# S5 branch re-laid out so that odd group pairs swap their partition halves, from parameter load to output evacuation, with one input reload and a budget retune

A Trainium2 kernel in Tile, reviewed for correctness before it was run.

## The reference

~~~python
import math
import jax, jax.numpy as jnp
from jax import lax
import numpy as np
D_MODEL = 2048
BATCH = 1
SEQ = 256
DEPTH = 2
CHUNK = 64
Q_BLOCK = 128
D_MIX = D_MODEL
D_ATT = D_MIX // 2
D_SSM = D_MIX - D_ATT
N_HEADS = 8
HEAD_DV = D_ATT // N_HEADS
HEAD_DK = HEAD_DV // 2
SSM_GROUP = 16
N_GROUPS = D_SSM // SSM_GROUP
STATE = 64
N_BUCKETS = 32
MAX_DISTANCE = 128
EPS = 1e-6
NEG_INF = -1e30
D_IN = 4 * D_ATT + 2 * D_SSM
kernel_name = "hybrid_diffattn_s5_parallel_heads"
def lambda_init_fn(layer_idx):
    return 0.8 - 0.6 * math.exp(-0.3 * layer_idx)
def rmsnorm(x, g):
    xf = x.astype(jnp.float32)
    y = xf * lax.rsqrt(jnp.mean(xf * xf, axis=-1, keepdims=True) + EPS)
    return (y * g.astype(jnp.float32)).astype(x.dtype)
def t5_bucket(rel):
    half = N_BUCKETS // 2
    max_exact = half // 2
    n = jnp.abs(rel)
    nf = jnp.maximum(n, 1).astype(jnp.float32)
    large = max_exact + (jnp.log(nf / max_exact) / math.log(MAX_DISTANCE / max_exact)
                         * (half - max_exact)).astype(jnp.int32)
    large = jnp.minimum(large, half - 1)
    return jnp.where(rel > 0, half, 0) + jnp.where(n < max_exact, n, large)
def diff_attention(q, k, v, lam, rel_bias):
    bsz, seq = q.shape[0], q.shape[1]
    scale = HEAD_DK ** -0.5
    k_pos = jnp.arange(seq, dtype=jnp.int32)
    k_chunk = k_pos // CHUNK
    table = rel_bias.astype(jnp.float32)
    def one_block(i):
        start = i * Q_BLOCK
        qb = lax.dynamic_slice_in_dim(q, start, Q_BLOCK, axis=1)
        q_pos = start + jnp.arange(Q_BLOCK, dtype=jnp.int32)
        logits = jnp.einsum("bqhmd,bkhmd->bmhqk", qb, k).astype(jnp.float32) * scale
        bias = jnp.transpose(table[t5_bucket(k_pos[None, :] - q_pos[:, None])], (2, 0, 1))
        allowed = k_chunk[None, :] <= (q_pos // CHUNK)[:, None]
        logits = jnp.where(allowed, logits + bias, NEG_INF)
        p = jax.nn.softmax(logits, axis=-1)
        w = p[:, 0] - lam * p[:, 1]
        return jnp.einsum("bhqk,bkhd->bqhd", w.astype(v.dtype), v)
    out = lax.map(one_block, jnp.arange(seq // Q_BLOCK, dtype=jnp.int32))
    return jnp.transpose(out, (1, 0, 2, 3, 4)).reshape(bsz, seq, N_HEADS, HEAD_DV)
def _diag_linear_combine(e1, e2):
    a1r, a1i, b1r, b1i = e1
    a2r, a2i, b2r, b2i = e2
    ar = a2r * a1r - a2i * a1i
    ai = a2r * a1i + a2i * a1r
    br = a2r * b1r - a2i * b1i + b2r
    bi = a2r * b1i + a2i * b1r + b2i
    return (ar, ai, br, bi)
def s5_ssm(u, a_re, a_im, log_dt, b_re, b_im, c_re, c_im, d_skip):
    f32 = jnp.float32
    bsz, seq = u.shape[0], u.shape[1]
    uf = u.astype(f32)
    ug = uf.reshape(bsz, seq, N_GROUPS, SSM_GROUP)
    a_re = a_re.astype(f32)
    a_im = a_im.astype(f32)
    b_re = b_re.astype(f32)
    b_im = b_im.astype(f32)
    dt = jnp.exp(log_dt.astype(f32))[:, None]
    mag = jnp.exp(dt * a_re)
    ab_re = mag * jnp.cos(dt * a_im)
    ab_im = mag * jnp.sin(dt * a_im)
    den = a_re * a_re + a_im * a_im
    nr = ab_re - 1.0
    cf_re = (nr * a_re + ab_im * a_im) / den
    cf_im = (ab_im * a_re - nr * a_im) / den
    bb_re = cf_re[..., None] * b_re - cf_im[..., None] * b_im
    bb_im = cf_re[..., None] * b_im + cf_im[..., None] * b_re
    bu_re = jnp.einsum("gpc,bsgc->bsgp", bb_re, ug)
    bu_im = jnp.einsum("gpc,bsgc->bsgp", bb_im, ug)
    at_re = jnp.broadcast_to(ab_re, (1, seq, N_GROUPS, STATE))
    at_im = jnp.broadcast_to(ab_im, (1, seq, N_GROUPS, STATE))
    _, _, h_re, h_im = lax.associative_scan(
        _diag_linear_combine, (at_re, at_im, bu_re, bu_im), axis=1)
    y = (jnp.einsum("gcp,bsgp->bsgc", c_re.astype(f32), h_re)
         - jnp.einsum("gcp,bsgp->bsgc", c_im.astype(f32), h_im))
    return y.reshape(bsz, seq, D_SSM) + d_skip.astype(f32) * uf
def setup_inputs(seed: int = 0) -> dict:
    key = jax.random.key(seed)
    ks = jax.random.split(key, 20)
    f32 = jnp.float32
    nrm = lambda k, shape, s: jax.random.normal(k, shape, f32) * s
    x = jax.random.normal(ks[0], (BATCH, SEQ, D_MODEL), f32)
    rel_bias = nrm(ks[1], (N_BUCKETS, N_HEADS), 0.1)
    pre_norm_g = 1.0 + nrm(ks[2], (DEPTH, D_MODEL), 0.02)
    post_norm_g = 1.0 + nrm(ks[3], (DEPTH, D_MODEL), 0.02)
    w_in = nrm(ks[4], (DEPTH, D_MODEL, D_IN), D_MODEL ** -0.5)
    lambda_q1 = nrm(ks[5], (DEPTH, HEAD_DK), 0.1)
    lambda_k1 = nrm(ks[6], (DEPTH, HEAD_DK), 0.1)
    lambda_q2 = nrm(ks[7], (DEPTH, HEAD_DK), 0.1)
    lambda_k2 = nrm(ks[8], (DEPTH, HEAD_DK), 0.1)
    subln_g = 1.0 + nrm(ks[9], (DEPTH, HEAD_DV), 0.02)
    ssm_a_re = -0.5 + nrm(ks[10], (DEPTH, N_GROUPS, STATE), 0.01)
    ssm_a_im = (math.pi * jnp.arange(STATE, dtype=f32))[None, None, :] + nrm(ks[11], (DEPTH, N_GROUPS, STATE), 0.01)
    ssm_log_dt = jax.random.uniform(ks[12], (DEPTH, N_GROUPS), f32, math.log(1e-3), math.log(1e-1))
    ssm_b_re = nrm(ks[13], (DEPTH, N_GROUPS, STATE, SSM_GROUP), (2 * SSM_GROUP) ** -0.5)
    ssm_b_im = nrm(ks[14], (DEPTH, N_GROUPS, STATE, SSM_GROUP), (2 * SSM_GROUP) ** -0.5)
    ssm_c_re = nrm(ks[15], (DEPTH, N_GROUPS, SSM_GROUP, STATE), (2 * STATE) ** -0.5)
    ssm_c_im = nrm(ks[16], (DEPTH, N_GROUPS, SSM_GROUP, STATE), (2 * STATE) ** -0.5)
    ssm_d = nrm(ks[17], (DEPTH, D_SSM), 1.0)
    w_glu = nrm(ks[18], (DEPTH, D_SSM, 2 * D_SSM), D_SSM ** -0.5)
    w_out = nrm(ks[19], (DEPTH, D_MIX, D_MODEL), D_MIX ** -0.5)
    return {"x": x, "rel_bias": rel_bias, "pre_norm_g": pre_norm_g, "post_norm_g": post_norm_g,
            "w_in": w_in, "lambda_q1": lambda_q1, "lambda_k1": lambda_k1,
            "lambda_q2": lambda_q2, "lambda_k2": lambda_k2, "subln_g": subln_g,
            "ssm_a_re": ssm_a_re, "ssm_a_im": ssm_a_im, "ssm_log_dt": ssm_log_dt,
            "ssm_b_re": ssm_b_re, "ssm_b_im": ssm_b_im, "ssm_c_re": ssm_c_re,
            "ssm_c_im": ssm_c_im, "ssm_d": ssm_d, "w_glu": w_glu, "w_out": w_out}
def reference(x, rel_bias, pre_norm_g, post_norm_g, w_in, lambda_q1, lambda_k1,
              lambda_q2, lambda_k2, subln_g, ssm_a_re, ssm_a_im, ssm_log_dt,
              ssm_b_re, ssm_b_im, ssm_c_re, ssm_c_im, ssm_d, w_glu, w_out):
    bsz, seq = x.shape[0], x.shape[1]
    split_at = [D_ATT, 2 * D_ATT, 3 * D_ATT, 4 * D_ATT, 4 * D_ATT + D_SSM]
    for l in range(DEPTH):
        h = rmsnorm(x, pre_norm_g[l])
        proj = jnp.einsum("bsd,de->bse", h, w_in[l])
        q, k, v, z_att, u, z_ssm = jnp.split(proj, split_at, axis=-1)
        lam_init = lambda_init_fn(l)
        lam = (jnp.exp(jnp.sum(lambda_q1[l].astype(jnp.float32) * lambda_k1[l].astype(jnp.float32)))
               - jnp.exp(jnp.sum(lambda_q2[l].astype(jnp.float32) * lambda_k2[l].astype(jnp.float32)))
               + lam_init)
        q = q.reshape(bsz, seq, N_HEADS, 2, HEAD_DK)
        k = k.reshape(bsz, seq, N_HEADS, 2, HEAD_DK)
        v = v.reshape(bsz, seq, N_HEADS, HEAD_DV)
        o_att = diff_attention(q, k, v, lam, rel_bias)
        o_att = rmsnorm(o_att, subln_g[l]) * (1.0 - lam_init)
        o_att = o_att.reshape(bsz, seq, D_ATT) * jax.nn.silu(z_att)
        y = s5_ssm(u, ssm_a_re[l], ssm_a_im[l], ssm_log_dt[l], ssm_b_re[l], ssm_b_im[l],
                   ssm_c_re[l], ssm_c_im[l], ssm_d[l]).astype(x.dtype)
        g = jnp.einsum("bsc,ce->bse", jax.nn.gelu(y), w_glu[l])
        g_val, g_gate = jnp.split(g, 2, axis=-1)
        o_ssm = g_val * jax.nn.sigmoid(g_gate) * jax.nn.silu(z_ssm)
        mix = jnp.einsum("bsc,cd->bsd", jnp.concatenate([o_att, o_ssm], axis=-1), w_out[l])
        x = x + rmsnorm(mix, post_norm_g[l])
    return x
_drawn_inputs = setup_inputs
def setup_inputs(seed=0):
    import zlib
    import numpy as np
    out = dict(_drawn_inputs(seed))
    spreads = {}
    factors = {'subln_g': 2.802,
     'ssm_a_re': 8.0,
     'ssm_b_re': 3.039,
     'ssm_b_im': 3.097,
     'ssm_c_re': 3.063,
     'ssm_c_im': 3.01}
    for name, (base, spread) in spreads.items():
        noise = np.random.default_rng([zlib.crc32(name.encode()), seed]).standard_normal(out[name].shape)
        drawn = base * np.exp(spread * noise) if base else spread * noise
        out[name] = __import__('jax').numpy.asarray(drawn.astype(out[name].dtype))
    for name, factor in factors.items():
        out[name] = (out[name] * factor).astype(out[name].dtype)
    return out
~~~

## The kernel before

This version passed the check below.

Parts that the change does not touch are left out, as marked.

~~~python
import math
from collections import deque
from contextlib import ExitStack
import concourse.bass as bass
import concourse.tile as tile
from concourse import mybir
from concourse._compat import with_exitstack
from concourse.masks import make_identity
F32 = mybir.dt.float32
F32R = mybir.dt.float32r
I32 = mybir.dt.int32
AF = mybir.ActivationFunctionType
ALU = mybir.AluOpType
AX = mybir.AxisListType
DEPTH = 2
D = 2048
HEADS = 8
NPAIR = 32
EPS = 1e-6
NK = 3.0 / 16.0
DK = math.sqrt(D)
NEG = -1e30
MAGIC = 12582912.0
SC = 70
# ... lines 25 to 27 left out
TB = 38
PG = 1
CAP = 1500.0
RES = 0.0
SA = 51
SD = 2
SB = (75, 65)
SE = (2, 2)
PB = (80, 79)
PD = (1, 1)
F0 = 7
EB = 400
W3 = 4
WB = 1
LT = 6
LB = 2
SX = 144
NA = 2
TPS = ([(0, 1024), (1024, 1024)], [(0, 512), (512, 768), (1280, 768)])
WY = 2
UB = 1500
YS = (3, 3)
GELU_C = math.sqrt(2.0 / math.pi)
BUCKET_STARTS = [0, 1, 2, 3, 4, 5, 6, 7, 8, 12, 16, 23, 32, 46, 64, 91]
COL = {"q": 0, "k": 1024, "v": 2048, "za": 3072, "u": 4096, "zs": 5120}
@with_exitstack
def hybrid_trunk(ctx: ExitStack, tc, x, rel_bias, pre_norm_g, post_norm_g, w_in, lambda_q1, lambda_k1,
# ... lines 55 to 57 left out
    V, A, P, G, SY = nc.vector, nc.scalar, nc.tensor, nc.gpsimd, nc.sync
    cp = ctx.enter_context(tc.tile_pool(name="cp", bufs=1))
    rp = ctx.enter_context(tc.tile_pool(name="rp", bufs=1))
    wp = ctx.enter_context(tc.tile_pool(name="wp", bufs=5))
    sp = ctx.enter_context(tc.tile_pool(name="sp", bufs=3))
    tp = ctx.enter_context(tc.tile_pool(name="tp", bufs=3))
    t5 = ctx.enter_context(tc.tile_pool(name="t5", bufs=2))
    ty = ctx.enter_context(tc.tile_pool(name="ty", bufs=1))
    scp = ctx.enter_context(tc.tile_pool(name="sc", bufs=1))
    st = ctx.enter_context(tc.tile_pool(name="st", bufs=2))
    pa = ctx.enter_context(tc.tile_pool(name="pa", bufs=4, space=bass.MemoryType.PSUM))
    pb = ctx.enter_context(tc.tile_pool(name="pb", bufs=4, space=bass.MemoryType.PSUM))
    dp = ctx.enter_context(tc.tile_pool(name="dp", bufs=1, space=bass.MemoryType.DRAM))
    def R(i, name, dt=F32):
        return rp.tile([128, 2048], dt, tag=f"r{i}", name=name)
    def side(name):
        return pb.tile([128, 512], F32, tag="side", name=name)
    def acc(name):
        return pa.tile([128, 512], F32, tag="acc", name=name)
    def tmp(name):
        return tp.tile([128, 256], F32, tag="tmp", name=name)
    def tmp5(name):
        return t5.tile([128, 512], F32, tag="tmp5", name=name)
# ... lines 81 to 85 left out
    def cost(o):
# ... lines 87 to 90 left out
        return 68 + n / 0.96
    def mm4(o, l, r, start, stop):
        n, m = r.shape[-1], l.shape[-1]
        pload[0] += max(4 * n, 512) / 2.4 / (128 // max(m, 32)) * (1.0 if m > 64 else 1.7)
        mm(o, l, r, start, stop)
    def mm(o, l, r, start, stop):
        P.matmul(o, lhsT=l, rhs=r, start=start, stop=stop, skip_group_check=True)
    def tt(o, a, b, op):
# ... lines 99 to 113 left out
    ident = cp.tile([128, 128], F32, name="ident")
    ones = cp.tile([128, 128], F32, name="ones")
    eye16 = cp.tile([128, 16], F32, name="eye16")
    bias = cp.tile([128, HEADS, 256], F32, name="bias")
    prm = cp.tile([128, 50], F32, name="prm")
    apow = cp.tile([128, 2, 64, 4], F32, name="apow")
    a4s = cp.tile([128, 2, 64], F32, name="a4s")
    cf = cp.tile([128, 2, 64], F32, name="cf")
    nlam = cp.tile([128, 2], F32, name="nlam")
    rbc = cp.tile([128, 256], F32, name="rbc")
    rst = cp.tile([128, 2, 2], F32, name="rst")
    ssx = cp.tile([128, 2, 5], F32, name="ssx")
    sso = cp.tile([128, 2, 5], F32, name="sso")
    t0t = cp.tile([128, 8, 64], F32, name="t0t")
    kt = cp.tile([128, 4, 2, 64], F32, name="kt")
    tabs = dp.tile([128, 3072], F32, name="tabs")
    tab = dp.tile([8, 384], F32, name="tab")
    uds = dp.tile([128, 2048], F32, name="uds")
    xsave = dp.tile([256, D], F32, name="xsave")
# ... lines 133 to 148 left out
    NCH = len(chunks)
    LAYER = NCH // DEPTH
    raw = {}
    split = {}
    def emit_dma(hs):
# ... lines 154 to 157 left out
        t = wp.tile([128, 1024], F32, tag="raw", name="raw")
# ... lines 159 to 177 left out
        else:
            SY.dma_start(out=tv, in_=src)
    weave = deque()
    late = {}
    urgent = deque()
    def fill(budget, force=False):
        while (budget > 0 and weave) or (urgent and (force or budget > 0)):
            if urgent:
# ... lines 186 to 195 left out
    def emit_hi(hs, halves=False):
# ... lines 197 to 202 left out
        elif hs == 2 * LAYER - LB:
            hold = rp.tile([128, 2048], F32R, tag="U", name="hold")
            hi = hold[:, 0:1024]
            late[hs] = hold[:, 1024:2048]
        else:
            hi = sp.tile([128, 1024], F32R, tag="hi", name="hi")
        for p in range(1 + halves):
            c = slice(512 * p, 512 * p + 512) if halves else slice(0, 1024)
            act(hi[:, c], raw[hs][:, c], AF.Copy)
        split[hs] = (hi, None)
    def emit_lo(hs, budget, halves=False):
        if hs >= 2 * NCH:
            return
        src, hi = raw.pop(hs), split[hs][0]
        lo = late[hs] if hs in late else sp.tile([128, 1024], F32R, tag="lo", name="lo")
        hf = hi.bitcast(F32)
        if (weave and budget > 0) or urgent:
            budget = UB if urgent else budget
            fill(budget / 3)
            for p in range(2):
                c = slice(512 * p, 512 * p + 512)
                tt(lo[:, c], src[:, c], hf[:, c], ALU.subtract)
                fill(budget / 3)
        elif halves:
            for p in range(2):
                c = slice(512 * p, 512 * p + 512)
                tt(lo[:, c], src[:, c], hf[:, c], ALU.subtract)
        else:
            tt(lo, src, hf, ALU.subtract)
        split[hs] = (hi, lo)
    def newton_ops(o, v, n, i=0):
        y = st.tile([128, n], F32, tag=f"nwy{n}{i}", name="nwy")
        h = st.tile([128, n], F32, tag=f"nwh{n}{i}", name="nwh")
# ... lines 236 to 247 left out
    S = {}
# ... lines 249 to 266 left out
    def run_second():
        room = 4
        again = True
        while again:
            again = False
            for g in list(gens):
                if waiting.get(g, 9) <= room:
# ... lines 274 to 279 left out
    def load_params():
        pt = R(7, "pt")
        SY.dma_start(out=pt[0:32, 0:128], in_=pre_norm_g.rearrange("l (k p) -> (l k) p", p=128))
        bt = R(8, "bt0")
        G.dma_start(out=pt[0:64, 128:256], in_=ssm_a_re.rearrange("l (m g) p -> (l m) (g p)", g=2))
# ... lines 285 to 289 left out
        G.dma_start(out=bt[16:18, 1408:1536], in_=subln_g)
        for i, v in enumerate((lambda_q1, lambda_k1, lambda_q2, lambda_k2)):
            G.dma_start(out=bt[0:2, 512 + 64 * i:576 + 64 * i], in_=v)
        S["pt"], S["bt0"] = pt, bt
    def params_gen():
# ... lines 295 to 300 left out
        ps = side("psp")
        tpose(ps[:, 0:128], pt[:, 128:256], ident)
        tpose(ps[:, 128:192], pt[0:64, 384:512], ident[0:64, 0:64])
        mm4(ps[0:8, 192:512], bt[0:32, 384:392], bt[0:32, 0:320], True, True)
        ps2 = side("psp2")
        mm4(ps2[0:8, 0:64], bt[0:32, 384:392], bt[0:32, 320:384], True, True)
        tpose(ps2[:, 64:82], bt[0:18, 1408:1536], ident[0:18, 0:18])
        w = pt[:, 512:].rearrange("p (a c) -> p a c", c=64)
        names = {}
        def T(nm):
            names.setdefault(nm, len(names))
            return w[:, names[nm]]
        act(T("ar"), ps[:, 0:64], AF.Copy)
        act(T("ai"), ps[:, 64:128], AF.Copy)
        act(T("ld"), ps[:, 128:192], AF.Copy)
        act(bt[0:8, 1024:1344], ps[0:8, 192:512], AF.Copy)
        act(bt[0:8, 1344:1408], ps2[0:8, 0:64], AF.Copy)
        act(prm[:, 32:50], ps2[:, 64:82], AF.Copy)
        weave.append(params_ops(T, bt))
        SY.dma_start(out=tab, in_=bt[0:8, 1024:1408])
        yield from until("lam")
        yield 1
        psl = side("psl")
        mm4(psl[:, 0:2], ones[0:2], bt[0:2, 1796:1798], True, True)
        for l in range(2):
            ts(nlam[:, l:l + 1], psl[:, l:l + 1], -(0.8 - 0.6 * math.exp(-0.3 * l)), None, ALU.add)
        S["params"] = True
        while cur[0] < TB:
            yield
        SY.dma_start(out=tabs, in_=tab.rearrange("h r -> (h r)").unsqueeze(0).to_broadcast([128, 3072]))
        for _ in range(8):
            yield
        SY.dma_start(out=bias, in_=bass.AP(tensor=tabs.tensor, offset=tabs.offset + 127,
                                          ap=[[3071, 128], [384, 8], [1, 256]]))
        G.memset(bias[0:64, :, 192:256], NEG)
# ... lines 336 to 343 left out
    def params_ops(T, bt):
        def exp_ops(o, xin):
# ... lines 346 to 356 left out
            yield stt(o, q, 1.0, t, ALU.add, ALU.mult)
        yield from exp_ops(T("dt"), T("ld"))
        yield mul(T("xr"), T("dt"), T("ar"))
        yield mul(T("th"), T("dt"), T("ai"))
        def trig_ops():
            t, n, r, x2, s, c = T("tt"), T("tn"), T("tr"), T("x2"), T("sn"), T("cs")
            yield ts(t, T("th"), 1.0 / (2 * math.pi), MAGIC, ALU.mult, ALU.add)
            yield ts(n, t, MAGIC, None, ALU.subtract)
            yield stt(r, n, -6.28125, T("th"), ALU.mult, ALU.add)
# ... lines 366 to 389 left out
        def cf_ops():
            yield ts(T("nr"), pr[0], 1.0, None, ALU.subtract)
            yield mul(T("den"), T("ar"), T("ar"))
            yield mul(T("d2"), T("ai"), T("ai"))
            yield tt(T("den"), T("den"), T("d2"), ALU.add)
            V.reciprocal(out=T("den"), in_=T("den"))
            yield cost(T("den"))
            for o, p, q, op in ((0, T("nr"), pi[0], ALU.add), (1, pi[0], T("nr"), ALU.subtract)):
                yield mul(T("d2"), p, T("ar"))
                yield mul(T("d3"), q, T("ai"))
                yield tt(T("d2"), T("d2"), T("d3"), op)
                yield mul(cf[:, o], T("d2"), T("den"))
# ... lines 402 to 420 left out
        yield tt(bt[0:2, 1794:1795], le[:, 1:2], le[:, 0:1], ALU.subtract)
        yield ts(bt[0:2, 1796:1798], ident[0:2, 0:2], bt[0:2, 1794:1795], None, ALU.mult)
        S["lam"] = True
    def prep_gen(l, slots):
        K = f"{l}"
        cslot, wslots, gslots = slots
        bt = R(2, "bt")
        cn = R(cslot, "cn")
        cm = R(4, "cm")
        G.memset(cm, 0.0)
        bv = bt[:, 0:1024].rearrange("p (a m c) -> p a m c", a=2, m=NPAIR)
        for a, src in enumerate((ssm_b_re, ssm_b_im)):
            SY.dma_start(out=bv[:, a], in_=src[l].rearrange("(m g) p c -> (g p) m c", g=2))
        cd = cn.rearrange("p (a b d q) -> p a b d q", a=2, b=8, d=2)
        for a, src in enumerate((ssm_c_re, ssm_c_im)):
            for d in range(2):
                SY.dma_start(out=cd[:, a, :, d], in_=src[l].rearrange("(b g) c p -> (g c) b p", g=8))
        for _ in range(4 if l else 6):
            yield
        cv = cn.rearrange("p (a b q) -> p a b q", a=2, b=8)
        cmv = cm.rearrange("p (m a q) -> p m a q", m=NPAIR, a=2)
        ccv = bt[:, 1024:2048].rearrange("p (a m c) -> p a m c", a=2, m=NPAIR)
        for a in range(2):
            for hb in range(2):
                yield 1
                ps = side("psc")
                for j in range(4):
                    tpose(ps[:, 128 * j:128 * j + 128], cv[:, a, 4 * hb + j], ident)
                yield
                psv = ps.rearrange("p (m g c) -> p m g c", g=2, c=16)
                for d in range(2):
                    rows = slice(64 * d, 64 * d + 64)
                    act(cmv[rows, 16 * hb:16 * hb + 16, a, 16 * d:16 * d + 16], psv[rows, :, d], AF.Copy,
                        scale=1.0 if a == 0 else -1.0)
                    act(ccv[rows, a, 16 * hb:16 * hb + 16], psv[rows, :, d], AF.Copy)
        yield from until("pw")
        while l and not S["zfree"]:
            yield
        if l == 0:
            zb = rp.tile([128, 4096], F32, tag="big", name="zb")
            zt = [zb[:, 0:2048], zb[:, 2048:4096]]
        else:
            zt = [R(5, "z0"), R(6, "z1")]
        tcn = R(cslot, "ztmp")
        weave.append(z_ops(l, bv, zt, tcn))
        if l:
            weave.append(g_ops(l, ccv, tcn, gslots))
        yield from until("z" + K)
        yield 1
        ps = side("pst")
        zv = [z.rearrange("p (a m q) -> p a m q", a=2, m=16) for z in zt]
        for b in range(8):
            for a in range(2):
                for q in range(4):
                    m = 4 * b + q
                    mm4(ps[32 * q:32 * q + 32, 64 * b:64 * b + 64], cmv[:, m, a], zv[m // 16][:, a, m % 16],
                       a == 0, a == 1)
        yield
        act(t0t, ps.rearrange("p (b q) -> p b q", b=8), AF.Copy)
        yield
        dd = tcn[:, 896:1024].rearrange("p (b c) -> p b c", b=8)
# ... lines 482 to 486 left out
        else:
            weave.append(g_ops(l, ccv, tcn, gslots))
        wi = []
        while l and not S["wfree"]:
            yield
        nb = 1 if l else 2
        for b0 in range(0, 8, nb):
            if b0 % 4 == 0:
                wi.append(R(wslots[b0 // 4], "wi"))
            yield nb
            pss = [side("psw") for _ in range(nb)]
            for b, ps in zip(range(b0, b0 + nb), pss):
                for pp in range(2):
                    m = 4 * b + 2 * pp
                    for a in range(2):
                        tpose(ps[:, 128 * (2 * pp + a):128 * (2 * pp + a) + 128],
                              zt[m // 16][:, 1024 * a + 64 * (m % 16):1024 * a + 64 * (m % 16) + 128], ident)
            yield
            for b, ps in zip(range(b0, b0 + nb), pss):
                psv = ps.rearrange("p (h a g q) -> p h a g q", h=2, a=2, g=2)
                wv = wi[b // 4].rearrange("p (b h r a q) -> p b h r a q", b=4, h=2, r=2, a=2)[:, b % 4]
                for r in range(2):
                    for g in range(2):
                        act(wv[64 * g:64 * g + 64, :, r], psv[64 * r:64 * r + 64, :, :, g], AF.Copy)
            if l and b0 == WB - 1:
                for _ in range(WY):
                    yield
        S["wi" + K] = [w.rearrange("p (b i q) -> p b i q", b=4, i=8) for w in wi]
        yield
    def z_ops(l, bv, zt, tcn):
        cfl = [cf[:, a, 32 * l:32 * l + 32] for a in range(2)]
        apl = [apow[:, a, 32 * l:32 * l + 32, :] for a in range(2)]
        for hf in range(2):
            zv = zt[hf].rearrange("p (a m e c) -> p a m e c", a=2, m=16, e=4)
            zl = zv[:, :, :, 3]
            ms = slice(16 * hf, 16 * hf + 16)
            br, bi = bv[:, 0, ms], bv[:, 1, ms]
            cr = cfl[0][:, ms].unsqueeze(2).to_broadcast([128, 16, 16])
            ci = cfl[1][:, ms].unsqueeze(2).to_broadcast([128, 16, 16])
# ... lines 526 to 541 left out
        S[f"z{l}"] = True
    def g_ops(l, ccv, tcn, gslots):
        while f"cmfree{l}" not in S:
            yield 100
        apl = [apow[:, a, 32 * l:32 * l + 32, :] for a in range(2)]
        gs = []
        for hf in range(2):
            gc = R(gslots[hf], "gc")
            gv = gc.rearrange("p (m a e c) -> p m a e c", m=16, a=2, e=4)
            ms = slice(16 * hf, 16 * hf + 16)
            cc = [ccv[:, a, ms].unsqueeze(2).to_broadcast([128, 16, 4, 16]) for a in range(2)]
            ap = [apl[a][:, ms].unsqueeze(3).to_broadcast([128, 16, 4, 16]) for a in range(2)]
            tg = tcn[:, 1024:2048].rearrange("p (m e c) -> p m e c", e=4, c=16)
# ... lines 555 to 563 left out
    def build(l, m):
        xt = S["xt"]
        pss = [side("psx")]
        pss.append(side("psx") if m == 0 else pss[0])
        for t in range(2):
            for i in range(2):
                k = 2 * m + i
                tpose(pss[i][:, 256 * i + 128 * t:256 * i + 128 * t + 128], xt[t][:, 128 * k:128 * k + 128], ident)
        for i in range(2):
            k = 2 * m + i
            act(S["hthi"][:, k], pss[i][:, 256 * i:256 * i + 256], AF.Copy, scale=pre_g[l][:, k:k + 1])
        for i in range(2):
            k = 2 * m + i
            stt(S["htlo"][:, k], pss[i][:, 256 * i:256 * i + 256], pre_g[l][:, k:k + 1],
                S["hthi"].bitcast(F32)[:, k], ALU.mult, ALU.subtract)
    def rstd_gen(l):
        xt = S["xt"]
        for n in range(4):
            for t in range(2):
                j = tmp5("junk")
                act(j, xt[t][:, 512 * n:512 * n + 512], AF.Square, accum_out=ssx[:, t, n:n + 1])
            yield
        dg = tmp("dg")
        def ops():
            v = st.tile([128, 2], F32, tag="nv", name="nv")
# ... lines 589 to 599 left out
        ps = side("psr")
        mm4(ps[:, 0:256], ones, dg, True, True)
        act(rbc, ps[:, 0:256], AF.Copy)
        S[f"rbc{l}"] = True
        yield
    def u_store(b0):
        cut = lambda t: t.rearrange("p (m b c) -> p m (b c)", m=4, b=8)[:, :, 64 * b0:64 * b0 + 256]
        SY.dma_start(out=cut(uds), in_=cut(S["u"]))
    def u_load(b0):
        src = uds.rearrange("(q g n) (m r) -> g m n q r", q=4, g=2, m=4)
        dst = S["U"].rearrange("p (q b) c -> p q (b c)", q=4)
        c = slice(64 * b0, 64 * b0 + 256)
        for g in range(2):
            for m in range(4):
                r = 64 * g + 16 * m
                SY.dma_start(out=dst[r:r + 16, :, c], in_=src[g, m, :, :, c])
    def toep_gen(l):
        S["t0"] = R(0, "t0").rearrange("p (j k i q c) -> p j k i q c", j=4, k=2, i=4, q=4)
        G.memset(S["t0"], 0.0)
        yield from until(f"cmfree{l}")
        yield 1
        ps = side("psu")
        for j in range(4):
            tpose(ps[:, 128 * j:128 * j + 128], t0t[:, 2 * j:2 * j + 2].rearrange("p k c -> p (k c)"), ident)
        yield
        for g in range(2):
            act(kt[:, :, g].rearrange("p j (q c) -> p j q c", q=4),
                ps.rearrange("p (j q g c) -> p j q g c", j=4, q=4, g=2)[:, :, :, g], AF.Copy)
        tv = S["t0"].rearrange("p j k i q c -> p j k i (q c)")
        yield
        for i in range(4):
            yield
            for g in range(2):
                for k in range(2):
                    SY.dma_start(out=tv[64 * g:64 * g + 16 * i + 16, :, k, i], in_=kt[64 * k + 48 - 16 * i:64 * k + 64, :, g])
        yield
    def s_gen(l):
        yield from until(f"wi{l}")
        H = rp.tile([128, 2, NPAIR, 64], F32, tag="big", name="H")
        S["H"] = H
        G.memset(H[:, :, :, 0:1], 0.0)
        U = S["U"]
        for b0 in range(0, 8, 2):
            while b0 >= 4 and not S["u2"]:
                yield
            yield 2
            pss = [side("pss") for _ in range(2)]
            for b, ps in zip((b0, b0 + 1), pss):
                wi = S[f"wi{l}"][b // 4]
                for q in range(4):
                    for a in range(2):
                        for g in range(2):
                            rows = slice(64 * g, 64 * g + 64)
                            c = 256 * a + 64 * q
                            mm4(ps[rows, c:c + 64], wi[rows, b % 4, 2 * q + a], U[rows, 8 * q + b], True, True)
            yield
            for b, ps in zip((b0, b0 + 1), pss):
                psv = ps.rearrange("p (a q c) -> p a q c", a=2, q=4)
                act(H[:, :, 4 * b:4 * b + 4, 1:64], psv[:, :, :, 0:63], AF.Copy)
        yield
        weave.append(scan_ops(l))
    def scan_ops(l):
        H = S["H"]
        ar = apow[:, 0, 32 * l:32 * l + 32, 3].unsqueeze(1).to_broadcast([128, 2, 32])
        ai = a4s[:, :, 32 * l:32 * l + 32]
        for s in range(2, 64):
            t1 = scp.tile([128, 2, 32], F32, tag="sc1", name="sc1")
            t2 = scp.tile([128, 2, 32], F32, tag="sc2", name="sc2")
            yield mul(t1, H[:, :, :, s - 1], ar) + SC
            yield mul(t2, H[:, ::-1, :, s - 1], ai)
            yield tt(t1, t1, H[:, :, :, s], ALU.add) + SC
            yield tt(H[:, :, :, s], t1, t2, ALU.add) + SC
        S[f"h{l}"] = True
    def y_gen(l, j):
        H, U = S["H"], S["U"]
# ... lines 675 to 678 left out
        yield 2
        py = [side("psy"), side("psz")]
        for q in range(4):
            for a in range(3):
                for k in range(2):
                    b = 2 * j + k
                    for g in range(2):
                        rows = slice(64 * g, 64 * g + 64)
                        po = py[g][64 * k:64 * k + 64, 64 * q:64 * q + 64]
                        if a < 2:
                            mm(po, H[rows, a, 4 * b + q], gc[rows, k, q, a], a == 0, False)
                        else:
                            mm(po, U[rows, 8 * q + b], S["t0"][rows, j, k, :, q], False, True)
                        pload[0] += 45
        S[f"ym{l}{j}"] = True
        yield
        yt = ty.tile([128, 1024], F32, tag="y", name="y")
        y, sq = yt[:, 0:512], yt[:, 512:1024]
        for g in range(2):
            pv = py[g][:, 0:256].rearrange("p (q i c) -> p i q c", q=4, i=4)
            cut = lambda t: t.rearrange("p (i q g c) -> p i q g c", q=4, i=4, g=2)[:, :, :, g]
            act(cut(y), pv, AF.Copy)
            act(cut(sq), pv, AF.Square, scale=math.sqrt(0.044715))
        stt(sq, sq, 1.0, y, ALU.add, ALU.mult)
        yield
        act(sq, sq, AF.Tanh, scale=GELU_C)
        stt(y, sq, 1.0, y, ALU.add, ALU.mult)
        if j == 0:
            yield from until(f"w{l}7")
            S["ghi"], S["glo"] = R(5, "ghi", F32R), R(6, "glo", F32R)
        S[f"yt{l}{j}"] = True
        yield
        yield 1
        pg = side("psg")
        for i in range(4):
# ... lines 714 to 716 left out
        lv = S["glo"].rearrange("p (b c i) -> p i b c", b=8, i=4)[:, :, 2 * j:2 * j + 2]
        yv = pg.rearrange("p (i b c) -> p i b c", i=4, b=2)
        act(hv, yv, AF.Copy)
        tt(lv, yv, hv.bitcast(F32), ALU.subtract)
        S[f"y{l}{j}"] = True
    BLK = (slice(256, 384), slice(0, 256))
    def soft_gen(l, h):
        q, k = S["q"], S["k"]
        if h == 0:
            S["att"] = R(2, "att")
            S["as"] = st.tile([128, 3, 16], F32, tag="as", name="as")
# ... lines 728 to 732 left out
        for o, t in ((0, 1), (256, 0)):
            n = 128 * t + 128
            for m in range(2):
                rows = slice(64 * m, 64 * m + 64)
                mm4(lg[m][:, o:o + n], q[rows, 256 * h + 128 * t:256 * h + 128 * t + 128], k[rows, 256 * h:256 * h + n], True, True)
        yield
        mx = st.tile([128, 4], F32, tag="mx", name="mx")
        sm = st.tile([128, 4], F32, tag="sm", name="sm")
        for m, p in enumerate((w_, e_)):
            for b, bb in enumerate((slice(128, 256), slice(0, 256))):
                V.tensor_tensor_reduce(out=p[:, BLK[b]], in0=lg[m][:, BLK[b]], in1=bias[:, h, bb], op0=ALU.add,
                                       op1=ALU.min, scale=-1.0, scalar=3e38, accum_out=mx[:, 2 * m + b:2 * m + b + 1])
                cost(p[:, BLK[b]])
        for m, p in enumerate((w_, e_)):
            for b in range(2):
                j = 2 * m + b
                act(p[:, BLK[b]], p[:, BLK[b]], AF.Exp, scale=-1.0, bias=mx[:, j:j + 1], accum_out=sm[:, j:j + 1])
        yield
        rc = s1[:, 0:2, 2 * h:2 * h + 2]
        V.reciprocal(out=rc, in_=sm.rearrange("p (m b) -> p m b", m=2))
        load[0] += 72
        cc = st.tile([128, 2], F32, tag="cc", name="cc")
# ... lines 755 to 758 left out
    def pv_gen(l, h):
# ... lines 760 to 767 left out
        wt = scp.tile([128, 384], F32, tag="wt", name="wt")
        act(wt, ps[:, 0:384], AF.Copy)
        yield 1
        po = side("po")
        vv = v.rearrange("p (t c) -> p t c", t=2)[:, :, 128 * h:128 * h + 128]
        mm4(po[:, 0:128], wt[:, 256:384], vv[:, 0], True, True)
        mm4(po[:, 128:256], wt[:, 0:128], vv[:, 0], True, False)
        mm4(po[:, 128:256], wt[:, 128:256], vv[:, 1], False, True)
        yield
        for b in range(2):
            j = tmp("junk")
            act(j[:, 0:128], po[:, 128 * b:128 * b + 128], AF.Square, accum_out=s1[:, 2, 2 * h + b:2 * h + b + 1])
        zv = za.rearrange("p (t c) -> p t c", t=2)[:, :, 128 * h:128 * h + 128]
        mul(zv, zv, po[:, 0:256].rearrange("p (t c) -> p t c", t=2))
        S[f"att{l}{h}"] = True
        if h % 4 == 3:
            w = slice(2 * (h - 3), 2 * (h - 3) + 8)
            sc = st.tile([128, 8], F32, tag=f"scal{h // 4}", name="scal")
            lam_init = 0.8 - 0.6 * math.exp(-0.3 * l)
            def ops():
                a = st.tile([128, 8], F32, tag="a8", name="a8")
# ... lines 789 to 798 left out
    def attfin_gen(l, h):
# ... lines 800 to 802 left out
        for t in range(2):
            c = slice(1024 * t + 128 * h, 1024 * t + 128 * h + 128)
            act(za[:, c], za[:, c], AF.Copy, scale=sc[:, 2 * (h % 4) + t:2 * (h % 4) + t + 1])
        yield
        yield 1
# ... lines 808 to 810 left out
        yield
        act(S["mxhi"][:, h], ps[:, 0:256], AF.Copy, scale=subg[l])
        stt(S["mxlo"][:, h], ps[:, 0:256], subg[l], S["mxhi"].bitcast(F32)[:, h], ALU.mult, ALU.subtract)
        yield
    def evac(l, seg, b, ac):
        if seg in ("U4", "u"):
            yield from until(f"rbc{l}")
            for j, a in enumerate(ac):
                bb = j if seg == "U4" else b
                o = S["u"].rearrange("p (m b c) -> p b c m", m=4, b=8)[:, bb]
# ... lines 821 to 824 left out
        elif seg == "v":
            for t in range(2):
                c0 = 1024 * t + 512 * (b // 4)
                act(S["v"][:, c0:c0 + 512], ac[t], AF.Copy, scale=rst[:, 0, t:t + 1])
        elif seg in ("za", "zs"):
            th = []
            for t in range(2):
                th.append(tmp5("th"))
                act(th[t], ac[t], AF.Tanh, scale=rst[:, 1, t:t + 1])
            yield
            for t in range(2):
# ... lines 836 to 875 left out
    def main(hs, only=None):
# ... lines 877 to 879 left out
        if seg == "U4":
# ... lines 881 to 884 left out
            def one(kk, j):
# ... lines 886 to 889 left out
                mm(o, hv[:, kk, c], S["htlo"][:, k], False, False)
                mm(o, lv[:, kk, c], S["hthi"][:, k], False, k == 15)
            if b == 3 and h == 1:
                for j in range(4):
# ... lines 894 to 900 left out
        elif seg in ("u", "q", "k"):
# ... lines 902 to 906 left out
            for kk in range(8):
                k = 8 * h + kk
                mm(o, hv[:, kk], S["hthi"][:, k], k == 0, False)
                mm(o, hv[:, kk], S["htlo"][:, k], False, False)
                mm(o, lv[:, kk], S["hthi"][:, k], False, k == 15)
            done = h == 1
        else:
# ... lines 914 to 925 left out
            if only is not None:
                done = False
                order = ((0, only), (1, only))
            else:
                order = ((0, 0), (1, 0), (0, 1), (1, 1)) if done else ((0, 0), (0, 1), (1, 0), (1, 1))
            for kk, t in order:
                k = 4 * (b % nb) + 2 * h + kk
                o = S["acc"][t]
                c = slice(128 * t, 128 * t + 128)
                mm(o, ah[:, k, c], hv[:, kk], k == 0, False)
                mm(o, ah[:, k, c], lv[:, kk], False, False)
                mm(o, al[:, k, c], hv[:, kk], False, k == kl)
        if done:
            S["done"] = evac(l, seg, b, S["acc"])
    def norm_ops(t):
        v = st.tile([128, 1], F32, tag=f"nv{t}", name="nv")
# ... lines 942 to 944 left out
    def rowend(t):
        j = tmp5("junk")
        act(j, S["acc"][t], AF.Square, accum_out=sso[:, t, 3:4])
        act(S["mg"][:, t, 1536:2048], S["acc"][t], AF.Copy, scale=-NK * DK)
        for _ in norm_ops(t):
            pass
# ... lines 951 to 953 left out
    def add_ops(l, t, pieces, store):
        xt, mg = S["xt"], S["mg"]
        for c0, n in pieces:
            c = slice(c0, c0 + n)
            stt(xt[t][:, c], mg[:, t, c], S["rs2"][:, t:t + 1], xt[t][:, c], ALU.mult, ALU.add)
            if store:
                dst = out[0] if l == DEPTH - 1 else xsave
                SY.dma_start(out=dst[128 * t:128 * t + 128, c], in_=xt[t][:, c])
            yield
    def residual(l, c0, n):
# ... lines 964 to 966 left out
    def hooks(l, s):
# ... lines 968 to 979 left out
        if s == 96:
            S["mxhi"] = rp.tile([128, 16, 256], F32R, tag="hthi", name="mxhi")
            S["mxlo"] = rp.tile([128, 16, 256], F32R, tag="htlo", name="mxlo")
        if s == 104:
            S["pg"] = R(7, "pg")
            SY.dma_start(out=S["pg"], in_=post_norm_g[l].unsqueeze(0).to_broadcast([128, D]))
        if s == 112:
            S["mg"] = rp.tile([128, 2, D], F32, tag="big", name="mg")
# ... lines 988 to 990 left out
        if s == 124:
            S["xt"] = [R(0, "xt0"), R(1, "xt1")]
            for t in range(2):
                src = x[0] if l == 0 else xsave
                SY.dma_start(out=S["xt"][t], in_=src[128 * t:128 * t + 128])
        if s == 11:
            S["U"] = rp.tile([128, NPAIR, 64], F32, tag="U", name="U")
# ... lines 998 to 1013 left out
        for j in range(4):
            if s == Y0[l] + YS[l] * j:
                at(cur[0], y_gen(l, j))
        for h in range(8):
            if s == 96 + h:
                at(cur[0], attfin_gen(l, h))
    def warm(n):
        w = acc("warm")
        for _ in range(n):
            mm(w[:, 0:128], ones, ones, True, True)
    cur = [0]
    BUDS = (2250.0, 2200.0)
    BUDL = 2100.0
    with tc.manual_schedule():
        V.memset(ones, 1.0)
        make_identity(nc, ident)
        V.memset(ssx[:, :, 4:5], EPS * D)
        V.memset(sso[:, :, 4:5], EPS * D)
        S["xt"] = [R(0, "xt0"), R(1, "xt1")]
        def load_x(n):
            for t in range(2):
                SY.dma_start(out=S["xt"][t][:, 512 * n:512 * n + 512], in_=x[0, 128 * t:128 * t + 128, 512 * n:512 * n + 512])
        act(cf[:, 0, 0:2], ones[:, 0:2], AF.Tanh)
        load_params()
        load_x(0)
# ... lines 1039 to 1048 left out
        P.transpose(ps[:, 0:32], S["pt"][0:32, 0:128], ident[0:32, 0:32])
        act(prm[:, 0:32], ps[:, 0:32], AF.Copy)
        warm(W1)
        at(PG, params_gen())
# ... lines 1053 to 1055 left out
        for hs in range(2 * NCH):
# ... lines 1057 to 1060 left out
            if s == 0:
# ... lines 1062 to 1065 left out
                if l:
                    S["rs2"] = st.tile([128, 2], F32, tag="rs2", name="rs2")
                    rowend(0)
                    for _ in add_ops(l - 1, 0, [(0, 512)], False):
                        pass
                    for q in range(hs - LB, hs):
                        main(q, 1)
                S["hthi"] = rp.tile([128, 16, 256], F32R, tag="hthi", name="hthi")
                S["htlo"] = rp.tile([128, 16, 256], F32R, tag="htlo", name="htlo")
                if l:
# ... lines 1076 to 1079 left out
                    rowend(1)
                    for _ in add_ops(l - 1, 1, [(0, 256), (256, 256)], False):
                        pass
                build(l, 0)
# ... lines 1084 to 1087 left out
                if l:
                    for t in range(2):
                        SY.dma_start(out=xsave[128 * t:128 * t + 128, 0:512], in_=S["xt"][t][:, 0:512])
                    residual(l - 1, 512, 256)
                else:
# ... lines 1093 to 1109 left out
            run_first(hs)
            bal = min(bal, CAP) + (BUDL if not l and s >= 44 else BUDS[l]) + pload[0] - load[0] - 1130
            load[0] = 0.0
            emit_lo(hs + 2, 0 if s >= SX else min(bal, EB) if s < F0 else bal - RES)
# ... lines 1114 to 1121 left out
        S["rs2"] = st.tile([128, 2], F32, tag="rs2", name="rs2")
# ... lines 1123 to 1131 left out
_INS = ["x", "rel_bias", "pre_norm_g", "post_norm_g", "w_in", "lambda_q1", "lambda_k1", "lambda_q2", "lambda_k2",
        "subln_g", "ssm_a_re", "ssm_a_im", "ssm_log_dt", "ssm_b_re", "ssm_b_im", "ssm_c_re", "ssm_c_im", "ssm_d",
        "w_glu", "w_out"]
_OUTS = [((1, 256, 2048), "float32")]
def _onehot(np):
    o = np.zeros((32, 384), np.float32)
    for r in range(383):
        rel = r - 255
        n = abs(rel)
        b = max(i for i, s in enumerate(BUCKET_STARTS) if s <= n)
        o[b + (16 if rel > 0 else 0), r] = 1.0
    return o
def kernel(**inputs):
# ... lines 1145 to 1148 left out
    from concourse.bass_utils import run_bass_kernel_spmd as _run
    nc = _bacc.Bacc("TRN2", target_bir_lowering=False, num_devices=1)
    arrays, args = {}, []
    for name in _INS:
        a = _np.ascontiguousarray(inputs[name])
        arrays[f"in_{name}_dram"] = a
        args.append(nc.dram_tensor(f"in_{name}_dram", a.shape, _mybir.dt.from_np(a.dtype), kind="ExternalInput").ap())
    a = _onehot(_np)
    arrays["in_onehot_dram"] = a
    args.append(nc.dram_tensor("in_onehot_dram", a.shape, _mybir.dt.from_np(a.dtype), kind="ExternalInput").ap())
    for i, (shape, dtype) in enumerate(_OUTS):
        dt = _mybir.dt.from_np(_np.dtype(dtype))
        args.append(nc.dram_tensor(f"out_{i}_dram", shape, dt, kind="ExternalOutput").ap())
# ... lines 1162 to 1166 left out
~~~

## The change

The state-input matmuls of the S5 scan use 64-row, 64-column tiles, and with each group tied to its own partition half only two of the four array positions were in use. The change stores every odd pair with its two groups exchanged between the halves, so the four matmuls of a step take all four tile positions and land in two PSUM banks without sharing a bank half. The A, B and C parameters, the Toeplitz operand and the y evacuation follow the new layout. U is reloaded from DRAM for odd pairs after the state-input step. The fill budget for late layer 0 is raised slightly to keep the scan on time.

~~~diff
--- before.py
+++ after.py
@@ -309,11 +309,14 @@
         names = {}
         def T(nm):
             names.setdefault(nm, len(names))
             return w[:, names[nm]]
-        act(T("ar"), ps[:, 0:64], AF.Copy)
-        act(T("ai"), ps[:, 64:128], AF.Copy)
-        act(T("ld"), ps[:, 128:192], AF.Copy)
+        for i, nm in enumerate(("ar", "ai", "ld")):
+            cut = lambda t: t.rearrange("p (m r) -> p r m", r=2)
+            pv, o = cut(ps[:, 64 * i:64 * i + 64]), cut(T(nm))
+            act(o[:, 0], pv[:, 0], AF.Copy)
+            for d in range(2):
+                act(o[64 * d:64 * d + 64, 1], pv[64 - 64 * d:128 - 64 * d, 1], AF.Copy)
         act(bt[0:8, 1024:1344], ps[0:8, 192:512], AF.Copy)
         act(bt[0:8, 1344:1408], ps2[0:8, 0:64], AF.Copy)
         act(prm[:, 32:50], ps2[:, 64:82], AF.Copy)
         weave.append(params_ops(T, bt))
@@ -429,31 +432,36 @@
         cm = R(4, "cm")
         G.memset(cm, 0.0)
         bv = bt[:, 0:1024].rearrange("p (a m c) -> p a m c", a=2, m=NPAIR)
         for a, src in enumerate((ssm_b_re, ssm_b_im)):
-            SY.dma_start(out=bv[:, a], in_=src[l].rearrange("(m g) p c -> (g p) m c", g=2))
+            for d in range(2):
+                for r in range(2):
+                    SY.dma_start(out=bv[64 * d:64 * d + 64, a, r::2],
+                                 in_=src[l].rearrange("(m r g) p c -> r g p m c", r=2, g=2)[r, d ^ r])
         cd = cn.rearrange("p (a b d q) -> p a b d q", a=2, b=8, d=2)
         for a, src in enumerate((ssm_c_re, ssm_c_im)):
             for d in range(2):
                 SY.dma_start(out=cd[:, a, :, d], in_=src[l].rearrange("(b g) c p -> (g c) b p", g=8))
         for _ in range(4 if l else 6):
             yield
         cv = cn.rearrange("p (a b q) -> p a b q", a=2, b=8)
         cmv = cm.rearrange("p (m a q) -> p m a q", m=NPAIR, a=2)
+        cmk = cm.rearrange("p (i k c) -> p i k c", k=8, c=16)
         ccv = bt[:, 1024:2048].rearrange("p (a m c) -> p a m c", a=2, m=NPAIR)
         for a in range(2):
             for hb in range(2):
                 yield 1
                 ps = side("psc")
                 for j in range(4):
                     tpose(ps[:, 128 * j:128 * j + 128], cv[:, a, 4 * hb + j], ident)
                 yield
-                psv = ps.rearrange("p (m g c) -> p m g c", g=2, c=16)
+                psv = ps.rearrange("p (i k c) -> p i k c", k=4, c=16)
                 for d in range(2):
                     rows = slice(64 * d, 64 * d + 64)
-                    act(cmv[rows, 16 * hb:16 * hb + 16, a, 16 * d:16 * d + 16], psv[rows, :, d], AF.Copy,
-                        scale=1.0 if a == 0 else -1.0)
-                    act(ccv[rows, a, 16 * hb:16 * hb + 16], psv[rows, :, d], AF.Copy)
+                    pick = psv[rows, :, 1:3] if d else psv[rows, :, 0::3]
+                    put = slice(2 * a + 1, 2 * a + 5, 3) if d else slice(2 * a, 2 * a + 6, 5)
+                    act(cmk[rows, 8 * hb:8 * hb + 8, put], pick, AF.Copy, scale=1.0 if a == 0 else -1.0)
+                    act(ccv[rows, a, 16 * hb:16 * hb + 16].rearrange("p (i r) c -> p i r c", r=2), pick, AF.Copy)
         yield from until("pw")
         while l and not S["zfree"]:
             yield
         if l == 0:
@@ -506,9 +514,9 @@
                 psv = ps.rearrange("p (h a g q) -> p h a g q", h=2, a=2, g=2)
                 wv = wi[b // 4].rearrange("p (b h r a q) -> p b h r a q", b=4, h=2, r=2, a=2)[:, b % 4]
                 for r in range(2):
                     for g in range(2):
-                        act(wv[64 * g:64 * g + 64, :, r], psv[64 * r:64 * r + 64, :, :, g], AF.Copy)
+                        act(wv[64 * g:64 * g + 64, :, r], psv[64 * r:64 * r + 64, :, :, g ^ r], AF.Copy)
             if l and b0 == WB - 1:
                 for _ in range(WY):
                     yield
         S["wi" + K] = [w.rearrange("p (b i q) -> p b i q", b=4, i=8) for w in wi]
@@ -613,26 +621,28 @@
             for m in range(4):
                 r = 64 * g + 16 * m
                 SY.dma_start(out=dst[r:r + 16, :, c], in_=src[g, m, :, :, c])
     def toep_gen(l):
-        S["t0"] = R(0, "t0").rearrange("p (j k i q c) -> p j k i q c", j=4, k=2, i=4, q=4)
+        S["t0"] = R(0, "t0").rearrange("p (j k i r h c) -> p j k i r h c", j=4, k=2, i=4, r=2, h=2)
         G.memset(S["t0"], 0.0)
         yield from until(f"cmfree{l}")
         yield 1
         ps = side("psu")
         for j in range(4):
             tpose(ps[:, 128 * j:128 * j + 128], t0t[:, 2 * j:2 * j + 2].rearrange("p k c -> p (k c)"), ident)
         yield
         for g in range(2):
-            act(kt[:, :, g].rearrange("p j (q c) -> p j q c", q=4),
-                ps.rearrange("p (j q g c) -> p j q g c", j=4, q=4, g=2)[:, :, :, g], AF.Copy)
-        tv = S["t0"].rearrange("p j k i q c -> p j k i (q c)")
-        yield
+            for r in range(2):
+                act(kt[:, :, g].rearrange("p j (r h c) -> p r j h c", r=2, h=2)[:, r],
+                    ps.rearrange("p (j h r g c) -> p g r j h c", j=4, h=2, r=2, g=2)[:, g, r], AF.Copy)
+        tv = S["t0"].rearrange("p j k i r h c -> p j k i r (h c)")
         for i in range(4):
-            yield
-            for g in range(2):
-                for k in range(2):
-                    SY.dma_start(out=tv[64 * g:64 * g + 16 * i + 16, :, k, i], in_=kt[64 * k + 48 - 16 * i:64 * k + 64, :, g])
+            for d in range(2):
+                yield
+                for r in range(2):
+                    for k in range(2):
+                        SY.dma_start(out=tv[64 * d:64 * d + 16 * i + 16, :, k, i, r],
+                                     in_=kt[64 * k + 48 - 16 * i:64 * k + 64, :, d ^ r, 32 * r:32 * r + 32])
         yield
     def s_gen(l):
         yield from until(f"wi{l}")
         H = rp.tile([128, 2, NPAIR, 64], F32, tag="big", name="H")
@@ -643,21 +653,28 @@
             while b0 >= 4 and not S["u2"]:
                 yield
             yield 2
             pss = [side("pss") for _ in range(2)]
-            for b, ps in zip((b0, b0 + 1), pss):
+            for b in (b0, b0 + 1):
                 wi = S[f"wi{l}"][b // 4]
-                for q in range(4):
+                for h in range(2):
                     for a in range(2):
-                        for g in range(2):
-                            rows = slice(64 * g, 64 * g + 64)
-                            c = 256 * a + 64 * q
-                            mm4(ps[rows, c:c + 64], wi[rows, b % 4, 2 * q + a], U[rows, 8 * q + b], True, True)
-            yield
-            for b, ps in zip((b0, b0 + 1), pss):
-                psv = ps.rearrange("p (a q c) -> p a q c", a=2, q=4)
-                act(H[:, :, 4 * b:4 * b + 4, 1:64], psv[:, :, :, 0:63], AF.Copy)
-        yield
+                        for r, g in ((0, 0), (1, 1), (1, 0), (0, 1)):
+                            rows, o = slice(64 * g, 64 * g + 64), 64 * (g ^ r)
+                            q, c = 2 * h + r, 256 * a + 64 * (2 * (b - b0) + h)
+                            mm4(pss[r][o:o + 64, c:c + 64], wi[rows, b % 4, 2 * q + a], U[rows, 8 * q + b], True, True)
+            yield
+            for r, ps in enumerate(pss):
+                psv = ps.rearrange("p (a j c) -> p a j c", a=2, j=4)
+                act(H[:, :, 4 * b0 + r:4 * b0 + 8:2, 1:64], psv[:, :, :, 0:63], AF.Copy)
+        yield
+        src = uds.rearrange("(q g n) (m r) -> g m n q r", q=4, g=2, m=4)
+        dst = U.rearrange("p (q b) c -> p q (b c)", q=4)
+        for d in range(2):
+            for m in range(4):
+                r = 64 * d + 16 * m
+                SY.dma_start(out=dst[r:r + 16, 1::2], in_=src[1 - d, m, :, 1::2])
+            yield
         weave.append(scan_ops(l))
     def scan_ops(l):
         H = S["H"]
         ar = apow[:, 0, 32 * l:32 * l + 32, 3].unsqueeze(1).to_broadcast([128, 2, 32])
@@ -687,19 +704,20 @@
                         po = py[g][64 * k:64 * k + 64, 64 * q:64 * q + 64]
                         if a < 2:
                             mm(po, H[rows, a, 4 * b + q], gc[rows, k, q, a], a == 0, False)
                         else:
-                            mm(po, U[rows, 8 * q + b], S["t0"][rows, j, k, :, q], False, True)
+                            mm(po, U[rows, 8 * q + b], S["t0"][rows, j, k, :, q % 2, q // 2], False, True)
                         pload[0] += 45
         S[f"ym{l}{j}"] = True
         yield
         yt = ty.tile([128, 1024], F32, tag="y", name="y")
         y, sq = yt[:, 0:512], yt[:, 512:1024]
         for g in range(2):
-            pv = py[g][:, 0:256].rearrange("p (q i c) -> p i q c", q=4, i=4)
-            cut = lambda t: t.rearrange("p (i q g c) -> p i q g c", q=4, i=4, g=2)[:, :, :, g]
-            act(cut(y), pv, AF.Copy)
-            act(cut(sq), pv, AF.Square, scale=math.sqrt(0.044715))
+            pv = py[g][:, 0:256].rearrange("p (h r i c) -> p h i r c", h=2, r=2, i=4)
+            yv = y.rearrange("p (i h k c) -> p h i k c", i=4, h=2, k=4)
+            for h in range(2):
+                act(yv[:, h, :, 1:3] if g else yv[:, h, :, 0::3], pv[:, h], AF.Copy)
+        act(sq, y, AF.Square, scale=math.sqrt(0.044715))
         stt(sq, sq, 1.0, y, ALU.add, ALU.mult)
         yield
         act(sq, sq, AF.Tanh, scale=GELU_C)
         stt(y, sq, 1.0, y, ALU.add, ALU.mult)
@@ -1022,9 +1040,9 @@
         for _ in range(n):
             mm(w[:, 0:128], ones, ones, True, True)
     cur = [0]
     BUDS = (2250.0, 2200.0)
-    BUDL = 2100.0
+    BUDL = 2140.0
     with tc.manual_schedule():
         V.memset(ones, 1.0)
         make_identity(nc, ident)
         V.memset(ssx[:, :, 4:5], EPS * D)
~~~

## The check

The check is the build for the chip, then a run in the instruction-level simulator with its race detector on. The run must end, and the outputs must be finite and agree with the reference within bounds. The ways it can end:

A. it passes
B. a data race: two accesses to the same memory (SBUF, PSUM or DRAM) that nothing orders, a PSUM bank conflict among them
C. a semaphore race: a wait that different increments can meet, or an increment or clear that is not ordered with a wait and can change what the wait sees
D. deadlock or hang: instructions wait on each other for ever, whether the build finds the cycle, the simulator stops, or the run times out
E. NaN or inf turns up in an output or on the way
F. wrong values: finite, but they differ from the reference by more than the check allows
G. a read of memory that was never written or still holds another tile's data, or an access out of bounds
H. the build refuses the kernel: no space, an operand or instruction that the hardware rules do not allow, or a check of the builder such as low-precision accumulation
I. the chip stops the program with an error

## The review, before the run

The invariant to test is this: pair `m = 4b + q`, `r = m % 2`, and partition half d holds group `g = d ^ r`. Each producer and consumer must agree with it.

**Parameters.** `cut` splits 64 columns `(l m)` into parity and index. Each layer has 32 pairs, so column parity is pair parity. Odd columns of half d come from rows `64 - 64 * d`, the other half. Cross-half ScalarE copies already existed in the `wv` evacuation. `apow`, `a4s` and `cf` follow elementwise.

**B.** `"(m r g) p c -> r g p m c"` at `[r, d ^ r]` gives [64,16,16] against `bv[..., a, r::2]`, also [64,16,16]. The four DMAs per part cover everything.

**C.** In `psv`, `k = 2r + g`. Half 0 needs k = 0, 3 (`0::3`) and half 1 needs 1, 2 (`1:3`).
- In `cmk`, `k = 4r + 2a + g`. Half 0 needs 2a and 2a+5, and half 1 needs 2a+1 and 2a+4. Both `put` slices give these, and the largest stop is 8.
- Columns stay keyed on g and the memset leaves the other block zero. So `t0t` rows remain `32q + 16g + c`, and the skip term still fits.

**wi.** Source half `g ^ r` goes to rows g, which keeps `wi` keyed on the group. U is still in its original layout at this point.

**s_gen PSUM.** The four matmuls go as follows:
- (r,g) = (0,0): row tile 0 to bank 0, low half.
- (1,1): row tile 64 to bank 1, low half.
- (1,0): row tile 0 to bank 1, high half.
- (0,1): row tile 64 to bank 0, high half.

The Trainium skill's PSUM page says that two row tiles writing one bank and quadrant collide. Here each bank half is written by only one row tile, on every trip. Each matmul is its own start/stop group, so clearing the written bits harms no partial sum.

**H.** Column `256a + 64(2(b-b0)+h)` is slot `j`. `4*b0 + r : 4*b0 + 8 : 2` gives pair `4b + 2h + r`, four entries for either r. At b0 = 6 the stop is 32.

**U reload.** This place is the newest hazard.
- It writes odd q of U after all `s_gen` matmuls have read them, a WAR that Tile tracks.
- The source is `uds` in DRAM, so the swap does not overwrite its own input.
- Both halves of `uds` were stored before `S["u2"]` let b0 = 4 run.
- Shapes are [16,2,512] on both sides, and half d takes group `1 - d`.
- It is emitted before `weave.append(scan_ops(l))`. The y matmuls use H after the scan, so they follow the reload in program order.
- The SY queue may stall on PE, but PE's matmuls are earlier in program order, so no cycle forms.

**Toeplitz.** `kt` is now `(r h c)`. `tv[..., k, i, r]` takes `d ^ r`, columns `32r:32r+32`, [16i+16,4,32] on both sides. The reader indexes `q % 2, q // 2`, and its moving operand is still [64,4,16] with i stride 64. The memset view is contiguous as before, so one more named dimension should fold away.

**y.** `py[0]` fills k = 0, 3 and `py[1]` fills 1, 2, for both h. That is 4 × 128 = 512 columns, so y is fully written before `act(sq, y, AF.Square, ...)`. The numerics do not change.

**Least trusted: emission timing.** `s_gen` gains two yields and `toep_gen` several. The scan costs about 62 × 750 ns of VectorE work and must finish before the GLU chunks read `ghi`/`glo`. The gates between them are partly in omitted lines. `BUDL` rises by 40 ns per half step, which over some 40 half steps offsets about one to two lost steps. `until` gates order the y path. A slip past the GLU chunks would show as a build-time lookup failure or an unwritten read.

Chances: A 0.86, B 0.02, C 0.01, D 0.02, E 0.01, F 0.03, G 0.02, H 0.03, I 0.00.

Forecast: A.

## The result

The version passed the check. It also gave the right result on a Trainium2 chip.

## Which parts matter

Each of these was run through the same check:

- the change without its part at lines 617 to 634 (from `S["t0"] = R(0, "t0").rearrange("p (j k i q c) -> p j k i q c", j=4, k=`) of the kernel before: was refused by the build ("AssertionError: matmul output free dimension mismatch: expected 4 (rhs free dimension), but got 64 /   line 275, in run_second: advance(g) /   line 257, in advance: r = next(g)")
- the change without its part at lines 647 to 691 (from `for b, ps in zip((b0, b0 + 1), pss):`) of the kernel before: was refused by the build ("AssertionError: matmul output free dimension mismatch: expected 128 (rhs free dimension), but got 64 /   line 275, in run_second: advance(g) /   line 257, in advance: r = next(g)")

## Why

The rule behind the change is that pair `m`, with `r = m % 2`, keeps group `d ^ r` in partition half d. A permutation of this kind gives right numbers only if every producer and consumer agrees, and the pass, with a right result on a Trainium2 chip, says that they do.

**PSUM in `s_gen`.** The old loop wrote group g's rows to `ps[rows, c:c + 64]`, so row half and output half were always equal. The new one reads rows `64 * g` and writes `pss[r][o:o + 64, ...]` with `o = 64 * (g ^ r)`.
- Bank 0 gets g = 0 in its low half and g = 1 in its high half.
- Bank 1 gets g = 1 low and g = 0 high.

So one bank half is always written by one row tile. The Trainium skill's PSUM page says that writes from different row tiles into one bank and quadrant collide when they run at the same time. Had the banks stayed indexed by `b`, (0,0) and (1,1) would both have written the low half of one bank from different row tiles (not run).

**H.** Column slot `2 * (b - b0) + h` of bank r goes to `4 * b0 + r:4 * b0 + 8:2`, which is pair `4b + 2h + r`. Four adjacent pairs as the target instead would put columns in the wrong pairs (not run).

**U.** The state-input matmuls use U keyed on the group, so `wi` is evacuated with `g ^ r` and stays keyed on the group too. The Toeplitz matmul in `y_gen` needs U in the swapped form. The reload fills `dst[r:r + 16, 1::2]` from `src[1 - d, m, :, 1::2]`. Its source is the DRAM copy `uds`, so no half overwrites the other's source. It is emitted after the last `mm4` that reads U and before `weave.append(scan_ops(l))`. Tile orders the write after the earlier reads and before later ones. Left out, odd pairs would multiply the wrong group's input and give finite wrong values (not run).

**C and the skip tile.** In `cmk`, `k = 4r + 2a + g`. The two `put` slices pick 2a and 2a+5 for half 0, and 2a+1 and 2a+4 for half 1. The output columns stay keyed on the group, so `t0t` keeps its row meaning.

**Toeplitz tile and its reader.** `toep_gen` stores `(j k i r h c)` and `y_gen` reads `q % 2, q // 2`. The two runs with a part left out decide that these belong together.
- With the old five-name tile, the new index leaves only the four i values: "expected 4 (rhs free dimension), but got 64".
- With the old index `q` on the new tile (that run also leaves out the new `s_gen` packing and the reload), i, h and c remain, 4 × 2 × 16 = 128: "expected 128 (rhs free dimension), but got 64".

Both stop at the build, so neither tests a value.

**y.** `0::3` and `1:3`, over both h, fill all 512 columns before `act(sq, y, AF.Square, ...)` reads them.

**What stays open.** No run isolates the bank split, the reload, the parameter swaps or the `BUDL` value. The line that sets `S["u2"]` and the first lines of `y_gen` are not printed, so the order of the stores to `uds`, the reload and its reader rests on the pass rather than on a quoted gate. No timing is shown, so whether the denser packing saves time is not settled.

## On a chip

The Trainium skill's PSUM page says that two row tiles writing one bank and quadrant at the same time raise an error on the chip, or give silently wrong sums at one or two columns; the check counts a PSUM bank conflict as a data race, but nothing shown says whether it sees one between two row tiles of TensorE. The code keeps each bank half to one row tile in `s_gen`, and the run on a Trainium2 chip gave the right result.

## The review in hindsight

The forecast of A was right. The deciding step was stating the invariant, "partition half d holds group `g = d ^ r`", and holding every producer and consumer against it, together with the four-line table of row tiles, banks and halves in `s_gen`.

Two statements were firmer than the printed code allows. "Both halves of `uds` were stored before `S["u2"]` let b0 = 4 run" depends on a setter that is not printed. "so they follow the reload in program order" depends on a wait at the head of `y_gen` that is not printed either. The second matters more: had the matmuls of `y_gen` been emitted between the evacuation to H and the reload, the tracked order would have given them the old layout of U and an H before its scan, and so finite wrong values (not run). The review put its doubt on the GLU chunks and a build or unwritten-read failure instead. The pass bears both statements out.

The remark that the six-name memset view "should fold away" was also left as an expectation; the build accepted it.

## What to carry to other kernels

When a tile's layout is permuted, write the new index rule once and check it against every writer and reader. In the two runs here, a Toeplitz storage and index that disagreed broke the operand's shape. A build refusal of that kind catches shapes alone, so a swap that keeps the shape needs its indices counted out by hand. When small matmuls are spread over more array positions, list row tile, bank and partition half for each, and check that no bank quadrant can be written by two row tiles at the same time.
